# A change to a kernel

A Trainium2 kernel in raw Bass. Each change is traced through the code before it is run; then its result is given, and at the end why.

## The inputs

From the reference program:

~~~python
D_MODEL = 1024
BATCH = 1
SEQ = 512
DEPTH = 1
N_META = 16
D_CONV_GRP = D_MODEL
CONV_WIDTH = 3
CONV_HEADS = 8
SSD_HEADS = 16
SSD_HEAD_DIM = 64
D_SSD = SSD_HEADS * SSD_HEAD_DIM
SSD_GROUPS = 4
D_STATE = 128
SSD_CONV = 4
CHUNK = 128
D_MIX = D_CONV_GRP + D_SSD
SSD_XBC = D_SSD + 2 * SSD_GROUPS * D_STATE
D_IN_PROJ = 3 * D_CONV_GRP + D_SSD + SSD_XBC + SSD_HEADS
N_EXPERTS = 32
TOP_K = 4
D_FF = D_MODEL
SWIGLU_ALPHA = 1.702
SWIGLU_LIMIT = 7.0
MOE_BLOCK = 128
EPS = 1e-5
kernel_name = "hymba_conv_ssd_moe_layer"
_drawn_inputs = setup_inputs
def setup_inputs(seed: int = 0) -> dict:
    key = jax.random.key(seed)
    ks = jax.random.split(key, 24)
    f32 = jnp.float32
    nrm = lambda k, shp, s: jax.random.normal(k, shp, f32) * s
    dt = jnp.exp(jax.random.uniform(ks[9], (DEPTH, SSD_HEADS), f32)
                 * (jnp.log(0.1) - jnp.log(0.001)) + jnp.log(0.001))
    return {
        "x": nrm(ks[0], (BATCH, SEQ, D_MODEL), 1.0),
        "meta_tokens": nrm(ks[1], (N_META, D_MODEL), 1.0),
        "norm_mix_w": 1.0 + nrm(ks[2], (DEPTH, D_MODEL), 0.02),
        "w_in": nrm(ks[3], (DEPTH, D_MODEL, D_IN_PROJ), D_MODEL ** -0.5),
        "conv_short_w": nrm(ks[4], (DEPTH, CONV_WIDTH, D_CONV_GRP), CONV_WIDTH ** -0.5),
        "conv_norm_w": 1.0 + nrm(ks[5], (DEPTH, D_CONV_GRP), 0.02),
        "ssd_conv_w": nrm(ks[6], (DEPTH, SSD_CONV, SSD_XBC), SSD_CONV ** -0.5),
        "ssd_conv_b": nrm(ks[7], (DEPTH, SSD_XBC), 0.01),
        "ssd_dt_bias": dt + jnp.log(-jnp.expm1(-dt)),
        "ssd_a_log": jnp.log(jax.random.uniform(ks[8], (DEPTH, SSD_HEADS), f32, 1.0, 16.0)),
        "ssd_d": 1.0 + nrm(ks[10], (DEPTH, SSD_HEADS), 0.1),
        "ssd_norm_w": 1.0 + nrm(ks[11], (DEPTH, D_SSD), 0.02),
        "w_out": nrm(ks[12], (DEPTH, D_MIX, D_MODEL), D_MIX ** -0.5),
        "norm_ffn_w": 1.0 + nrm(ks[13], (DEPTH, D_MODEL), 0.02),
        "router_w": nrm(ks[14], (DEPTH, D_MODEL, N_EXPERTS), D_MODEL ** -0.5),
        "router_b": nrm(ks[15], (DEPTH, N_EXPERTS), 0.01),
        "w_gate_up": nrm(ks[16], (DEPTH, N_EXPERTS, D_MODEL, 2 * D_FF), D_MODEL ** -0.5),
        "b_gate_up": nrm(ks[17], (DEPTH, N_EXPERTS, 2 * D_FF), 0.01),
        "w_down": nrm(ks[18], (DEPTH, N_EXPERTS, D_FF, D_MODEL), D_FF ** -0.5),
        "b_down": nrm(ks[19], (DEPTH, N_EXPERTS, D_MODEL), 0.01),
        "norm_final_w": 1.0 + nrm(ks[20], (D_MODEL,), 0.02),
    }
def setup_inputs(seed=0):
    import zlib
    import numpy as np
    out = dict(_drawn_inputs(seed))
    spreads = {}
    factors = {'b_gate_up': 8.0, 'b_down': 8.0, 'norm_final_w': 2.946}
    for name, (base, spread) in spreads.items():
        noise = np.random.default_rng([zlib.crc32(name.encode()), seed]).standard_normal(out[name].shape)
        drawn = base * np.exp(spread * noise) if base else spread * noise
        out[name] = __import__('jax').numpy.asarray(drawn.astype(out[name].dtype))
    for name, factor in factors.items():
        out[name] = (out[name] * factor).astype(out[name].dtype)
    return out
~~~

## The kernel

This version passes the check below. Parts that the changes do not touch are left out, as marked.

~~~python
from contextlib import ExitStack
import numpy as np
import concourse.bass as bass
from concourse import mybir
F32 = mybir.dt.float32
F32R = mybir.dt.float32r
BF16 = mybir.dt.bfloat16
I32 = mybir.dt.int32
U32 = mybir.dt.uint32
ALU = mybir.AluOpType
ACT = mybir.ActivationFunctionType
AX_X = mybir.AxisListType.X
ds = bass.ds
P = 128
D = 1024
KC = D // P
META = 16
SEQ = 512
LEN = META + SEQ
TT = SEQ // P
HEADS, HD = 16, 64
GROUPS = 4
PER_GROUP = HEADS // GROUPS
XBC_TILES = 16
EXPERTS, TOPK = 32, 4
EPS = 1e-5
ALPHA, LIMIT = 1.702, 7.0
BLOCK = 96
BLOCKS_MAX = -(-SEQ // BLOCK)
CAPACITY = BLOCKS_MAX * BLOCK
LIST = 2 * EXPERTS
PAD = 4096
# ... lines 33 to 44 stand in the diff
PAR = {}
_n = 0
# ... lines 47 to 51 left out
class Steps:
    def __init__(self, eng, sem):
        self.eng, self.sem, self.before, self.n = eng, sem, 0, 0
    def done(self, ins):
        ins.then_inc(self.sem, 1)
        self.n += 1
    def settled(self):
        self.eng.wait_ge(self.sem, self.before + self.n)
    def enter(self, i, per):
        self.start, self.per = self.before + self.n, per
        self.before, self.n = i * per + self.start, 0
    def leave(self, times):
        assert self.n == self.per, (self.n, self.per)
        self.before, self.n = self.start + self.per * times, 0
def build(nc, xT_d, xrow_d, par_d, wdt_d, win_d, wout_d, rows_d, rw_d, rb_d, moe_d, bgu_d, bd_d, out_d):
    ctx = ExitStack()
    with ctx:
        def sem(name):
            return ctx.enter_context(nc.semaphore(name))
        def sb(name, shape, dt=F32):
            return ctx.enter_context(nc.sbuf_tensor(name, shape, dt))
        acs_d = nc.dram_tensor("acs_scratch", [TT, HEADS, P], F32).ap()
        n2_d = nc.dram_tensor("n2_scratch", [SEQ, D], F32).ap()
        table_d = nc.dram_tensor("slot_table", [EXPERTS * CAPACITY, 2], I32).ap()
# ... lines 76 to 91 stand in the diff
        with nc.sbuf_tensor("reg_tq", [P, 2 * 532 + 2 * LEN], F32) as reg_tq:
            pass
# ... lines 94 to 100 stand in the diff
            if len(shape) == 2:
                v = v.rearrange("p (a b) -> p a b", a=shape[0])
            if len(shape) == 3:
                v = v.rearrange("p (a b c) -> p a b c", a=shape[0], b=shape[1])
            return v
# ... lines 106 to 122 left out
        z_sb = view(reg_v, 0, 2, SEQ)
        sq_odd = view(reg_t, 0, 2, 532)
        score = view(ring, 4 * PIECE, HEADS, P)
# ... lines 126 to 157 stand in the diff
        wdt = sb("wdt", [P, KC * HEADS])
        dtk = sb("dtk", [P, (TT + 1) * 80])
        dec = sb("dec", [P, HEADS])
        ident = sb("ident", [P, P])
# ... lines 162 to 185 left out
        blocks = sb("blocks", [P, 2 * LIST + 6], I32)
        idx_next = sb("idx_next", [P, 2], I32)
# ... lines 188 to 197 stand in the diff
        nh_ready, nl_ready = sem("nh_ready"), sem("nl_ready")
        wh_ready, wl_ready = sem("wh_ready"), sem("wl_ready")
        rs_raw, rs_root = sem("rs_raw"), sem("rs_root")
        tile_done, free_a, free_b = sem("tile_done"), sem("free_a"), sem("free_b")
# ... lines 202 to 212 left out
        yz_ready, group_done, ys_ready = sem("yz_ready"), sem("group_done"), sem("ys_ready")
# ... lines 214 to 217 left out
        n2T_done, n2T_ready, logit_done, top_ready, gate_e, m_ready = (
# ... lines 219 to 233 stand in the diff
        yk_in, o_sum, o_ms, o_ready, out_out = (
# ... lines 235 to 240 left out
        B_TILES, B_USES = 6, 8
        TD_B = XBC_TILES
        TD_C = TD_B + B_USES * TT
        WT_B = XBC_TILES
        WT_C = WT_B + B_TILES * TT
        FREE_C = 1 + XBC_TILES // 2 + 4 * TT
        FREE0 = 1 + XBC_TILES // 2
# ... lines 248 to 260 stand in the diff
            return par[:, ds(PAR[name] + at, n)]
        block = ctx.enter_context(nc.Block())
        @block.sync
        def _(sp):
# ... lines 265 to 268 left out
            sp.dma_start(slot(0)[:, 0:KC * 256], win_d[0]).then_inc(w_in[0], 16)
            sp.dma_start(wdt[:, :], wdt_d).then_inc(par_in, 16)
            sp.dma_start(slot(1)[:, 0:KC * 256], win_d[1]).then_inc(w_in[1], 16)
            sp.dma_start(rw[:, :], rw_d).then_inc(router_in, 16)
            sp.dma_start(rb[:, :], rb_d).then_inc(router_in, 16)
            def hold(sem, value):
                sp.wait_ge(sem, value)
                sp.sem_inc(sp_passed, 1)
            with sp.Fori(1, A_ITER) as i:
                for s in range(2):
                    hold(wl_ready, i * A_TILES - 1 + s)
                    sp.dma_start(slot(s)[:, 0:KC * 256], win_d[ds(2 * i + s, 1)]).then_inc(w_in[s], 16)
# ... lines 281 to 295 left out
            sp.dma_start(acs_d.rearrange("c h l -> h c l"),
                         t2[0:HEADS, META:LEN].rearrange("h (c l) -> h c l", c=TT)).then_inc(acs_out, 16)
# ... lines 298 to 300 left out
            for s in range(4):
                if s < 3:
                    sp.wait_ge(wl_ready, WT_B + B_TILES * (TT - 1) + 4 + s)
                sp.dma_start(slot(s)[:, 0:KC * 256], win_d[8 + 3 * TT + s]).then_inc(w_in[s], 16)
            sp.wait_ge(y_done, TT)
            def wout(r, s):
                sp.dma_start(slot(s)[:, 0:2 * D], wout_d[r]).then_inc(w_in[s], 16)
# ... lines 308 to 312 left out
            sp.wait_ge(y_free, TT)
# ... lines 314 to 326 stand in the diff
                if m + 2 < TT:
                    sp.dma_start(x_res[:, m % 2, :], xrow_d[(m + 2) * P:(m + 3) * P, :]).then_inc(x_res_in[m % 2], 16)
                if m == 2:
                    for n in range(8):
# ... lines 331 to 333 left out
                        else:
                            q = n % SLOTS
                            sp.dma_start(slot(q), moe_d[0, q]).then_inc(w_in[q], 16)
            sp.wait_ge(list_ready, 1)
            sp.dma_start(list_d, more_i[0:EXPERTS, 0:2]).then_inc(list_out, 16)
# ... lines 339 to 364 stand in the diff
                    sp.wait_ge(o_sum, m - 2)
                rows = yk_d[0:DUMP].rearrange("(k t) d -> t k d", k=TOPK)[m * P:(m + 1) * P]
                if 0 < m < TT - 1:
                    sp.dma_start(yk[:, m % 3 * TOPK:(m % 3 + 1) * TOPK, :], rows).then_inc(yk_in[m % 3], 16)
                else:
                    for hf in range(2):
                        sp.dma_start(yk[:, 2 * hf:2 * hf + 2, :], rows[:, 2 * hf:2 * hf + 2, :]
                                     ).then_inc(yk_in[0] if hf == 0 else yk_half[m // (TT - 1)], 16)
# ... lines 373 to 377 left out
        def _(pool):
# ... lines 379 to 409 left out
            def hold(*waits):
                for sem, value in waits:
                    pool.wait_ge(sem, value)
                pool.sem_inc(pool_passed, 1)
# ... lines 414 to 430 left out
            pool.wait_ge(table_out, 16 * TT * TOPK)
            for s in n2_out:
                pool.wait_ge(s, 16 * TT // 2)
            def gather():
                g.indirect_dma_start(out=xg[0:BLOCK, :], out_offset=None, in_=n2_d,
                                     in_offset=bass.IndirectOffsetOnAxis(ap=idx_next[0:BLOCK, 0:1].bitcast(U32), axis=0),
                                     bounds_check=SEQ - 1, oob_is_err=False).then_inc(x_in, 16)
            def scatter():
                g.indirect_dma_start(out=yk_d, in_=y_sb[0:BLOCK, :], in_offset=None,
                                     out_offset=bass.IndirectOffsetOnAxis(ap=idx_prev[0:BLOCK, 1:2].bitcast(U32), axis=0),
                                     bounds_check=DUMP + BLOCK - 1, oob_is_err=False).then_inc(y_out, 16)
            pool.dma_start(idx_next[0:BLOCK, :], table_d[0:BLOCK, :]).then_inc(idx_in, 16)
            pool.wait_ge(idx_in, 16)
# ... lines 444 to 476 stand in the diff
            hold((y_out, n_blocks * 16 + 16))
        @block.scalar
        def _(act):
# ... lines 480 to 489 left out
            for c in range(KC):
                act.wait_ge(norm_ready, c + 1)
                a.copy(n_hi[:, c, :], nT[:, c, :]).then_inc(nh_ready, 1)
            def split(n, done, s, t, here=None):
                if here is not None:
                    act.wait_ge(w_in[s], here)
                if done is not None:
                    act.wait_ge(tile_done, done)
                a.copy(w_hi[:, n % 2, :], slot(s)[:, t * KC * P:(t + 1) * KC * P]).then_inc(wh_ready, 1)
# ... lines 499 to 507 left out
            for c in range(TT + 1):
                lo, hi = (0, META) if c == 0 else (META + (c - 1) * P, META + c * P)
# ... lines 510 to 567 left out
            for k in range(KC):
# ... lines 569 to 583 left out
                if g >= 2:
                    act.wait_ge(ys_ready, 2 * g - 2)
# ... lines 586 to 589 left out
            def root(m):
                act.wait_ge(h2_ready, m + 1)
                a.activation(junk, h2[:, m, :], ACT.Square, accum_out=small[:, m:m + 1]).then_inc(h2_ss, 1)
                act.wait_ge(rs_raw, GROUPS + 1 + m)
                a.activation(small[:, m:m + 1], small[:, m:m + 1], ACT.Sqrt).then_inc(rs_root, 1)
            def route(m):
                act.wait_ge(n2T_done, m + 1)
                act.wait_ge(logit_done, m)
                a.copy(n2T.rearrange("p c t -> p (c t)"),
                       bank[:, 2 * m:2 * m + 2, :].rearrange("p a b -> p (a b)")).then_inc(n2T_ready, 1)
# ... lines 600 to 611 stand in the diff
            route(1)
# ... lines 613 to 658 stand in the diff
                act.wait_ge(o_sum, m + 1)
                a.activation(junk, o_sb[m], ACT.Square, accum_out=small[:, m:m + 1]).then_inc(h2_ss, 1)
# ... lines 661 to 663 left out
        def _(dve):
# ... lines 665 to 667 left out
            def rooted(base=None):
                roots[0] += 1
                dve.wait_ge(rs_root, roots[0] if base is None else base)
# ... lines 671 to 673 left out
            for hf in range(2):
                v.tensor_scalar(t1[:, hf * HALF:(hf + 1) * HALF], pair(hf, 0, HALF), 1.0 / D, EPS, ALU.mult, ALU.add
                                ).then_inc(free[hf], 1)
# ... lines 677 to 708 left out
            for c in range(TT + 1):
                lo, hi = (0, META) if c == 0 else (META + (c - 1) * P, META + c * P)
# ... lines 711 to 737 left out
            v.tensor_tensor(xw[0:META, :, :], bank[0:META, 4:6, :].rearrange("p a (h d) -> p (a h) d", d=HD),
                            dtk[0:META, 32:48].unsqueeze(2).to_broadcast([META, HEADS, HD]), ALU.mult).then_inc(meta_x, 1)
            dve.wait_ge(meta_done, 1)
            v.tensor_copy(state.rearrange("p h d -> p (h d)"),
# ... lines 742 to 749 stand in the diff
                    return i * 4 + FREE0 + n
# ... lines 751 to 756 left out
                def head_norms(i, gated=None):
# ... lines 758 to 763 left out
                    for t in range(2):
                        yc = y_turns[:, ds(i * 2 + t, 1), :].rearrange("p o l -> p (o l)")
                        v.scalar_tensor_tensor(yc, yc, par[:, ds(i * 2 + (t + PAR["conv_norm"] - 2), 1)],
                                               sqb[:, t, 0:SEQ], ALU.mult, ALU.mult).then_inc(yc_ready, 1)
# ... lines 768 to 879 left out
            def choose(m):
# ... lines 881 to 898 left out
                v.tensor_copy(m_bf[:, m * EXPERTS:(m + 1) * EXPERTS], logit).then_inc(m_ready, 1)
# ... lines 900 to 902 left out
                gm = gates[:, m * TOPK:(m + 1) * TOPK]
                steps.done(v.tensor_scalar(gm, gm, small[:, 6:7], None, ALU.mult))
            def place(m):
# ... lines 906 to 908 left out
                steps.done(v.tensor_tensor(picked, onehot[:, m * TOPK:(m + 1) * TOPK, :],
                                           posb[:, m, :].unsqueeze(1).to_broadcast([P, TOPK, EXPERTS]), ALU.mult))
                steps.settled()
                pm = pos_f[:, m * TOPK:(m + 1) * TOPK]
# ... lines 913 to 922 stand in the diff
            place(0)
# ... lines 924 to 951 left out
            for k in range(TOPK):
                for m in range(TT):
# ... lines 954 to 956 left out
                    else:
                        ins = v.scalar_tensor_tensor(gm[:, m, :], onehot[:, c, :], gates[:, c:c + 1], gm[:, m, :],
                                                     ALU.mult, ALU.add)
# ... lines 960 to 1008 stand in the diff
                b = 2 * (m % 2)
                v.tensor_tensor(h2[:, m, :], h2[:, m, :], bank[:, b:b + 2, :].rearrange("p a b -> p (a b)"), ALU.add
# ... lines 1011 to 1038 left out
        def _(pe):
            mm = nc.tensor.matmul
# ... lines 1041 to 1071 left out
            for c in range(TT + 1):
                lo, hi = (0, META) if c == 0 else (META + (c - 1) * P, META + c * P)
# ... lines 1074 to 1089 left out
            with pe.Fori(0, TT) as i:
# ... lines 1091 to 1128 left out
                for t in range(2):
                    pe.wait_ge(sq_ready, i * 2 + (KC + 1 + t))
                    pe.wait_ge(free[t], i * 4 + FREE0 + 3)
                    mm(pair(t, 0, SEQ), ones[:, :], sqb[:, t, 0:SEQ], start=True, stop=True).then_inc(tile_done, 1)
# ... lines 1133 to 1139 left out
            for k in range(KC):
# ... lines 1141 to 1143 left out
                pe.wait_ge(free[k % 2], FREE_C + k // 2)
                for c in range(KC):
# ... lines 1146 to 1154 stand in the diff
            pe.wait_ge(state_ready, TT + 1)
# ... lines 1156 to 1164 left out
            def wout_here(r):
                pe.wait_ge(w_in[WOUT_SLOT[r]], 16 * WOUT_USE[r])
# ... lines 1167 to 1229 left out
            pe.sem_inc(out_done, 1)
# ... lines 1231 to 1233 left out
            def x_transposes(n):
                pe.wait_ge(x_in, n * 16)
                for c in range(KC):
                    ins = nc.tensor.transpose(bank[:, 6 + c // 4, (c % 4) * BLOCK:(c % 4 + 1) * BLOCK],
                                              xg[0:BLOCK, c * P:(c + 1) * P], ident[0:BLOCK, 0:BLOCK])
                ins.then_inc(xtr_done, 1)
            pe.wait_ge(gm_ready, 1)
            for m in range(TT):
                ins = nc.tensor.transpose(bank[0:EXPERTS, 5, m * P:(m + 1) * P], gm[:, m, :], ident[:, :])
            ins.then_inc(gmT_done, 1)
# ... lines 1244 to 1305 stand in the diff
            for m in range(TT):
# ... lines 1307 to 1312 left out
def kernel(**inputs):
# ... lines 1314 to 1334 left out
    w_in = a["w_in"][0]
# ... lines 1336 to 1340 left out
    win = np.stack([tiled(np.concatenate([w_in[:, m:m + P], w_in[:, n:n + P]], axis=1)) for m, n in pairs])
# ... lines 1342 to 1357 stand in the diff
    args = [nc.dram_tensor(k, x.shape, mybir.dt.from_np(x.dtype), kind="ExternalInput").ap() for k, x in arrays.items()]
    out = nc.dram_tensor("out_0", (SEQ, D), F32, kind="ExternalOutput").ap()
# ... lines 1360 to 1362 left out
~~~

## The check

Each version is built for the chip and then run in the instruction-level simulator with its race detector on. The run must end, and the outputs must be finite and agree with the reference within bounds. A version can fail by a data race, a semaphore race, a deadlock, NaN or inf, wrong values, a read of memory that it has not written, or a refusal by the build. The simulator fills memory that was never written with NaN and refuses most reads of bytes that still belong to an earlier tile.

## Change 1, to the kernel above

~~~diff
--- before.py
+++ after.py
@@ -33,12 +33,13 @@
 GU, DN = 8, 4
 PIECE = KC * 256
 PIECES = GU + DN
-BUFFERS = 3
-POOL_PIECES = (5, 10)
-N_POOL = len(POOL_PIECES)
-N_DVE = PIECES - N_POOL
+LANES, LANE = 4, 32
+OWN = 384
+BANK_FF = OWN // 2
+SHARED = 128
+Y_OWN, Y_SHARED = 768, 256
+DUMP = TOPK * SEQ
 FF_HALF = 512
-DUMP = TOPK * SEQ
 SLOTS = 6
 HALF = LEN // 2
 CHALF = (SEQ + 4) // 2
@@ -76,16 +77,19 @@
         list_d = nc.dram_tensor("block_list", [EXPERTS, 2], I32).ap()
         yk_d = nc.dram_tensor("expert_rows", [DUMP + BLOCK, D], F32).ap()
         ring = sb("ring", [P, SLOTS * PIECE])
-        reg_a = sb("reg_a", [P, XBC_TILES * LEN])
+        with nc.sbuf_tensor("reg_a", [P, XBC_TILES * LEN], F32) as reg_a:
+            pass
+        late_a = sb("late_a", [P, 7360])
+        bias_t = sb("bias_t", [P, XBC_TILES * LEN - 7360], F32R)
         with nc.sbuf_tensor("reg_vcs", [P, (2 + 2 * KC) * SEQ], F32) as reg_vcs:
             pass
-        moe_r = sb("moe_r", [P, 3200], F32R)
-        moe_f = sb("moe_f", [P, (2 + 2 * KC) * SEQ - 3200])
+        moe_f = sb("moe_f", [P, 9088])
+        sel = sb("sel", [P, P], F32R)
         reg_v, reg_cs = reg_vcs[:, 0:2 * SEQ], reg_vcs[:, 2 * SEQ:]
-        n_hi = sb("n_hi", [P, KC, LEN], F32R)
-        n_lo = sb("n_lo", [P, KC, LEN], F32R)
-        w_hi = sb("w_hi", [P, 2, KC * P], F32R)
-        w_lo = sb("w_lo", [P, 2, KC * P], F32R)
+        with (nc.sbuf_tensor("n_hi", [P, KC, LEN], F32R) as n_hi, nc.sbuf_tensor("n_lo", [P, KC, LEN], F32R) as n_lo,
+              nc.sbuf_tensor("w_hi", [P, 2, KC * P], F32R) as w_hi, nc.sbuf_tensor("w_lo", [P, 2, KC * P], F32R) as w_lo):
+            pass
+        ring2 = sb("ring2", [P, 2 * KC * LEN + 4 * KC * P])
         reg_k = sb("reg_k", [P, XBC_TILES * P])
         reg_x = sb("reg_x", [P, 2 * D])
         reg_b = sb("reg_b", [P, 2 * D])
@@ -94,7 +98,7 @@
         bias_r = sb("bias_r", [P, 2 * 532 + 2 * LEN], F32R)
         reg_t, reg_q = reg_tq[:, 0:2 * 532], reg_tq[:, 2 * 532:]
         def slot(s):
-            return ring[:, s * PIECE:(s + 1) * PIECE]
+            return ring[:, s * PIECE:(s + 1) * PIECE] if s < SLOTS else ring2[:, (s - SLOTS) * PIECE:(s - SLOTS + 1) * PIECE]
         def view(region, at, *shape):
             n = int(np.prod(shape))
             v = region[:, at:at + n]
@@ -126,32 +130,30 @@
         acs_b = view(ring, 5 * PIECE, HEADS, P)
         pk, t1, t2, t3 = (view(reg_cs, LEN * (KC + n), LEN) for n in range(4))
         pad_tile = view(reg_cs, LEN * (KC + 4), EXPERTS * CAPACITY * 2 // P).bitcast(I32)
-        h2 = view(reg_a, 0, TT, D)
+        h2 = view(late_a, 0, TT, D)
         w_ffn, w_fin = view(reg_k, 0, D), view(reg_k, D, D)
         x_res = view(reg_x, 0, 2, D)
         n2b = view(reg_b, 0, 2, D)
         n2T = view(reg_v, 0, KC, P)
-        junk = view(reg_a, 7360, D)
-        onehot = view(reg_a, 4096, TT * TOPK, EXPERTS)
-        posb = view(reg_a, 4608, TT, EXPERTS)
-        picked = view(reg_a, 4736, TOPK, EXPERTS)
-        logit = view(reg_a, 4864, EXPERTS)
-        flag = view(reg_a, 4928, EXPERTS, BLOCKS_MAX - 1)
-        cum = view(reg_a, 5120, EXPERTS * (BLOCKS_MAX - 1))
-        hit = view(reg_a, 5312, EXPERTS * (BLOCKS_MAX - 1))
-        hit2 = view(reg_a, 5504, EXPERTS * (BLOCKS_MAX - 1))
-        gm = view(reg_a, 5696, TT, EXPERTS)
-        b_down = view(reg_a, 5824, D)
-        gT = view(reg_a, 6848, TT, P)
-        xg = view(moe_f, 0, D)
+        junk = view(late_a, 5824, D)
+        onehot = view(late_a, 4096, TT * TOPK, EXPERTS)
+        posb = view(late_a, 4608, TT, EXPERTS)
+        picked = view(late_a, 4736, TOPK, EXPERTS)
+        logit = view(late_a, 4864, EXPERTS)
+        flag = view(late_a, 4928, EXPERTS, BLOCKS_MAX - 1)
+        cum = view(late_a, 5120, EXPERTS * (BLOCKS_MAX - 1))
+        hit = view(late_a, 5312, EXPERTS * (BLOCKS_MAX - 1))
+        hit2 = view(late_a, 5504, EXPERTS * (BLOCKS_MAX - 1))
+        gm = view(late_a, 5696, TT, EXPERTS)
+        b_down = view(reg_x, 0, D)
+        gT = view(late_a, 6848, TT, P)
+        xg = view(moe_f, 5120, D)
         y_sb = view(moe_f, 1024, D)
-        glu, sig, lin, actv = (view(moe_f, 2048 + n * FF_HALF, FF_HALF) for n in range(4))
-        x_hi, x_lo, act_hi, act_lo = (view(moe_r, n * KC * BLOCK, KC, BLOCK) for n in range(4))
-        sel = view(moe_r, 4 * KC * BLOCK, BLOCK)
-        bias_raw = reg_tq[0:64, 0:2 * D]
-        bias_hl = bias_r[0:64, 0:2 * D]
-        parts = [[t[:, :, :].rearrange("p c l -> p (c l)") for t in pair_] for pair_ in ((n_hi, w_hi), (n_lo, w_lo))]
-        wp_hi, wp_lo = ([part[0][:, 0:2 * D], part[0][:, 2 * D:4 * D], part[1][:, 0:2 * D]] for part in parts)
+        xT = view(moe_f, 2048, KC, BLOCK)
+        actT = [view(moe_f, 2816 + n * OWN, 3, P) for n in range(2)]
+        glu, sig, lin, actv = (view(moe_f, 3584 + n * OWN, 2, BANK_FF) for n in range(4))
+        N_BIAS = 4 * 2 * BANK_FF
+        bias_raw = reg_tq[:, 0:N_BIAS]
         yk = view(ring, 0, 3 * TOPK, D)
         o_sb = [view(r, n * D, D) for r in (reg_b, reg_x) for n in range(2)]
         par = sb("par", [P, PAR_W])
@@ -188,10 +190,11 @@
         idx_now = sb("idx_now", [P, 2], I32)
         idx_prev = sb("idx_prev", [P, 2], I32)
         sel_of = sb("sel_of", [P, EXPERTS])
+        sel_lane = sb("sel_lane", [P, P])
         bank = ctx.enter_context(nc.psum_tensor("bank", [P, 8, 512], F32))
         xT_in = [sem(f"xT_in{n}") for n in range(4)]
         par_in, rows_in, router_in = sem("par_in"), sem("rows_in"), sem("router_in")
-        w_in = [sem(f"w_in{s}") for s in range(SLOTS)]
+        w_in = [sem(f"w_in{s}") for s in range(PIECES)]
         consts = sem("consts")
         table_filled, acs_out, acs_in = sem("table_filled"), sem("acs_out"), sem("acs_in")
         sq_ready, sq_used, norm_ready = sem("sq_ready"), sem("sq_used"), sem("norm_ready")
@@ -219,15 +222,13 @@
             sem("n2T_done"), sem("n2T_ready"), sem("logit_done"), sem("top_ready"), sem("gate_e"), sem("m_ready"))
         rank_done, pos_ready, table_out, list_ready, list_out, list_in = (
             sem("rank_done"), sem("pos_ready"), sem("table_out"), sem("list_ready"), sem("list_out"), sem("list_in"))
-        idx_in, idx_moved, x_in, xtr_done, xh_ready, xT_ready = (
-            sem("idx_in"), sem("idx_moved"), sem("x_in"), sem("xtr_done"), sem("xh_ready"), sem("xT_ready"))
-        sel_base, sel_ready, bias_in, bias_temp, bias_ready = (
-            sem("sel_base"), sem("sel_ready"), sem("bias_in"), sem("bias_temp"), sem("bias_ready"))
-        hi_ready, lo_dve, lo_pool, hi_used, piece_used = (
-            sem("hi_ready"), sem("lo_dve"), sem("lo_pool"), sem("hi_used"), sem("piece_used"))
-        gu_free, glu_ready, sig_ready, act_ready = (
-            sem("gu_free"), sem("glu_ready"), sem("sig_ready"), sem("act_ready"))
-        atr_done, ah_ready, al_ready = sem("atr_done"), sem("ah_ready"), sem("al_ready")
+        idx_in, idx_moved, x_in, xtr_done, xT_ready = (
+            sem("idx_in"), sem("idx_moved"), sem("x_in"), sem("xtr_done"), sem("xT_ready"))
+        sel_ready, bias_in, bias_high, bias_ready = (
+            sem("sel_ready"), sem("bias_in"), sem("bias_high"), sem("bias_ready"))
+        piece_used, gu_free, glu_ready, sig_ready, act_ready = (
+            sem("piece_used"), sem("gu_free"), sem("glu_ready"), sem("sig_ready"), sem("act_ready"))
+        atr_done, actT_ready = sem("atr_done"), sem("actT_ready")
         y_ready, y_out, y_room = sem("y_ready"), sem("y_out"), sem("y_room")
         bd_in, gm_ready, gmT_done, gmT_ready, bias_done, bias_added = (
             sem("bd_in"), sem("gm_ready"), sem("gmT_done"), sem("gmT_ready"), sem("bias_done"), sem("bias_added"))
@@ -248,13 +249,9 @@
         WOUT_SLOT = [4, 5, 0, 1, 2, 3, 4, 5]
         WOUT_USE = [1, 1, 10, 10, 6, 2, 2, 2]
         LAST_TILE = [2, 3, 4, 5, 6, 7, 0, 1]
-        HELD = [11, 11, 6, 2, 2, 2]
+        HELD = [11, 11, 6, 2, 2, 2] + [0] * (PIECES - SLOTS)
         Z_AT = [(0, 0), (1, 0), (0, 1), (1, 1), (2, 0), (2, 1), (3, 0), (3, 1)]
         Z_USE = [9, 9, 5, 1]
-        def dve_count(q):
-            return sum(n not in POOL_PIECES for n in range(q + 1))
-        def pool_count(q):
-            return sum(n in POOL_PIECES for n in range(q + 1))
         def pair(k, hf, n):
             return bank[:, 2 * (k % 2) + hf, 0:n]
         def col(name, at, n=1):
@@ -314,13 +311,14 @@
             sp.dma_start(reg_k[:, :], rows_d).then_inc(rows_in, 16)
             for m in range(2):
                 sp.dma_start(x_res[:, m, :], xrow_d[m * P:(m + 1) * P, :]).then_inc(x_res_in[m], 16)
-            sp.dma_start(b_down[0:EXPERTS, :], bd_d).then_inc(bd_in, 16)
-            sp.wait_ge(ys_ready, 2 * GROUPS)
-            for n in range(2):
-                sp.dma_start(bias_raw[n * EXPERTS:(n + 1) * EXPERTS, :], bgu_d).then_inc(bias_in, 16)
             for r in (6, 7):
                 sp.wait_ge(wout_used, r - 5)
                 wout(r, WOUT_SLOT[r])
+            sp.wait_ge(ys_ready, 2 * GROUPS)
+            sp.dma_start(bias_raw, bgu_d).then_inc(bias_in, 16)
+            sp.wait_ge(tile_done, TD_C + KC)
+            for q in range(SLOTS, PIECES):
+                sp.dma_start(slot(q), moe_d[0, q]).then_inc(w_in[q], 16)
             for m in range(TT):
                 sp.wait_ge(n2_ready, m + 1)
                 sp.dma_start(n2_d[m * P:(m + 1) * P, :], n2b[:, m % 2, :]).then_inc(n2_out[m % 2], 16)
@@ -339,26 +337,20 @@
             sp.wait_ge(list_out, 16)
             sp.dma_start(blocks[0:1, 2 * EXPERTS:2 * LIST],
                          list_d.rearrange("(o q) t -> o (q t)", o=1)).then_inc(list_in, 16)
-            def pieces(j, e, first):
-                for q in range(first, PIECES):
-                    back, before = (j, q - SLOTS) if q >= SLOTS else (j - 1, q + PIECES - SLOTS)
-                    if before in POOL_PIECES:
-                        hold(lo_pool, back * N_POOL + pool_count(before))
-                    else:
-                        hold(lo_dve, back * N_DVE + dve_count(before))
-                    sp.dma_start(slot(q % SLOTS), moe_d[ds(e, 1), q].rearrange("o p w -> (o p) w")
-                                 ).then_inc(w_in[q % SLOTS], 16)
-            pieces(0, 0, SLOTS)
+            def pieces(j, e):
+                for q in range(PIECES):
+                    hold(piece_used, j * PIECES + (q + 1 - PIECES))
+                    sp.dma_start(slot(q), moe_d[ds(e, 1), q].rearrange("o p w -> (o p) w")).then_inc(w_in[q], 16)
             with sp.Fori(1, EXPERTS) as j:
-                pieces(j, j, 0)
+                pieces(j, j)
             sp.wait_ge(list_in, 16)
             n_blocks = sp.value_load(blocks[0:1, 2 * LIST + 4:2 * LIST + 5], min_val=EXPERTS, max_val=LIST - 1)
             with sp.If(n_blocks > EXPERTS):
                 with sp.Fori(EXPERTS, n_blocks) as j:
                     e = sp.value_load(blocks[0:1, ds(2 * j + 1, 1)], min_val=0, max_val=EXPERTS - 1)
-                    pieces(j, e, 0)
-            hold(lo_dve, n_blocks * N_DVE)
-            hold(lo_pool, n_blocks * N_POOL)
+                    pieces(j, e)
+            hold(piece_used, n_blocks * PIECES)
+            sp.dma_start(b_down[0:EXPERTS, :], bd_d).then_inc(bd_in, 16)
             hold(y_out, n_blocks * 16 + 16)
             for m in range(TT):
                 if m >= 3:
@@ -444,33 +436,22 @@
             gather()
             pool.wait_ge(list_in, 16)
             n_blocks = pool.value_load(blocks[0:1, 2 * LIST + 4:2 * LIST + 5], min_val=EXPERTS, max_val=LIST - 1)
-            pool.wait_ge(sel_base, 1)
-            g.tensor_copy(sel[0:64, :], sel_of[0:64, 0:1].to_broadcast([64, BLOCK])).then_inc(sel_ready, 1)
             pool.wait_ge(x_in, 16)
             steps.done(g.tensor_copy(idx_now[0:BLOCK, :], idx_next[0:BLOCK, :]))
             steps.settled()
             pool.sem_inc(y_room, 1)
             with pool.Fori(0, n_blocks) as j:
-                def low(q):
-                    hold((hi_ready, j * PIECES + q + 1), (piece_used, j * PIECES + q + 1))
-                    g.tensor_tensor(wp_lo[q % BUFFERS], slot(q % SLOTS), wp_hi[q % BUFFERS].bitcast(F32), ALU.subtract
-                                    ).then_inc(lo_pool, 1)
                 base = pool.value_load(blocks[0:1, ds(2 * j + 2, 1)], min_val=0, max_val=EXPERTS * CAPACITY - BLOCK)
                 pool.dma_start(idx_next[0:BLOCK, :], table_d[ds(base, BLOCK), :]).then_inc(idx_in, 16)
                 hold((idx_in, j * 16 + 32), (xtr_done, j + 1))
                 gather()
                 hold((y_ready, j + 1))
                 scatter()
-                hold((hi_used, j * PIECES + BUFFERS + 1))
-                e = pool.value_load(blocks[0:1, ds(2 * j + 3, 1)], min_val=0, max_val=EXPERTS - 1)
-                g.tensor_copy(sel[0:64, :], sel_of[0:64, ds(e, 1)].to_broadcast([64, BLOCK])).then_inc(sel_ready, 1)
                 hold((y_out, j * 16 + 16), (x_in, j * 16 + 32))
                 pool.sem_inc(y_room, 1)
                 g.tensor_copy(idx_prev[0:BLOCK, :], idx_now[0:BLOCK, :]).then_inc(idx_moved, 1)
                 hold((idx_moved, j * 2 + 1))
                 g.tensor_copy(idx_now[0:BLOCK, :], idx_next[0:BLOCK, :]).then_inc(idx_moved, 1)
-                for q in POOL_PIECES:
-                    low(q)
                 hold((idx_moved, j * 2 + 2))
             hold((y_ready, n_blocks + 1))
             scatter()
@@ -600,12 +581,21 @@
                 act.wait_ge(top_ready, m + 1)
                 a.activation(gates[:, m * TOPK:(m + 1) * TOPK], top[:, 0:TOPK], ACT.Exp, bias=small[:, 4:5],
                              accum_out=small[:, 5:6]).then_inc(gate_e, 1)
-            act.wait_ge(bias_in, 32)
-            act.wait_ge(piece_used, BUFFERS)
-            a.copy(wp_hi[0][0:64, :], bias_raw).then_inc(bias_temp, 1)
-            act.wait_ge(bias_temp, 1)
-            a.copy(bias_hl[0:EXPERTS, :], wp_hi[0][0:EXPERTS, :].bitcast(F32)).then_inc(bias_ready, 1)
+            act.wait_ge(bias_in, 16)
+            for n in range(LANES):
+                rows = slice(n * EXPERTS, (n + 1) * EXPERTS)
+                if n % 2 == 0:
+                    a.copy(bias_r[rows, 0:N_BIAS], bias_raw[rows, :]).then_inc(bias_ready, 1)
+            def bias_rest(half):
+                cols = slice(half * (N_BIAS // 2), (half + 1) * (N_BIAS // 2))
+                if half:
+                    act.wait_ge(bias_ready, 4)
+                for n in (1, 3):
+                    rows = slice(n * EXPERTS, (n + 1) * EXPERTS)
+                    a.copy(bias_t[rows, 0:N_BIAS // 2], bias_raw[rows, cols]).then_inc(bias_high, 1)
+            bias_rest(0)
             root(0)
+            bias_rest(1)
             root(1)
             route(0)
             root(2)
@@ -613,46 +603,25 @@
             route(2)
             root(3)
             route(3)
-            def x_transposed(n):
-                act.wait_ge(xtr_done, n)
-                a.copy(x_hi.rearrange("p (a c) t -> p a (c t)", a=2), bank[:, 6:8, 0:4 * BLOCK]).then_inc(xh_ready, 1)
-            def y_evict(count):
-                act.wait_ge(piece_used, count * PIECES - PIECES + BUFFERS)
-                act.wait_ge(y_room, count)
-                a.copy(y_sb[0:BLOCK, :], bank[0:BLOCK, 4:6, :].rearrange("p a b -> p (a b)")).then_inc(y_ready, 1)
             act.wait_ge(gmT_done, 1)
             a.copy(gT[0:EXPERTS].rearrange("p m t -> p (m t)"), bank[0:EXPERTS, 5, :]).then_inc(gmT_ready, 1)
-            x_transposed(1)
+            def y_evict(count):
+                act.wait_ge(piece_used, count * PIECES - PIECES)
+                act.wait_ge(y_room, count)
+                y = bank[:, 4:6, :].rearrange("p a b -> p (a b)")
+                for t in range(3):
+                    a.copy(y_sb[t * LANE:(t + 1) * LANE, Y_OWN:], y[3 * LANE:, t * Y_SHARED:(t + 1) * Y_SHARED])
+                a.copy(y_sb[0:BLOCK, 0:Y_OWN], y[0:BLOCK, 0:Y_OWN]).then_inc(y_ready, 1)
             act.wait_ge(list_in, 16)
             n_blocks = act.value_load(blocks[0:1, 2 * LIST + 4:2 * LIST + 5], min_val=EXPERTS, max_val=LIST - 1)
+            act.sem_inc(piece_used, 1)
             with act.Fori(0, n_blocks) as j:
-                def high(q):
-                    act.wait_ge(w_in[q % SLOTS], j * 32 + 16 * (HELD[q % SLOTS] + 1 + q // SLOTS))
-                    act.wait_ge(piece_used, j * PIECES + q + 1)
-                    a.copy(wp_hi[q % BUFFERS], slot(q % SLOTS)).then_inc(hi_ready, 1)
-                def gate(h):
+                y_evict(j + 1)
+                for h in range(2):
                     act.wait_ge(glu_ready, j * 2 + h + 1)
-                    a.activation(sig[0:BLOCK, :], glu[0:BLOCK, :], ACT.Sigmoid, scale=ALPHA).then_inc(sig_ready, 1)
-                def act_transposed(h):
+                    a.activation(sig, glu, ACT.Sigmoid, scale=ALPHA).then_inc(sig_ready, 1)
                     act.wait_ge(atr_done, j * 2 + h + 1)
-                    a.copy(act_hi[:, 4 * h:4 * h + 4, :].rearrange("p c t -> p (c t)"), bank[:, 6 + h, 0:4 * BLOCK]
-                           ).then_inc(ah_ready, 1)
-                high(0)
-                high(1)
-                y_evict(j + 1)
-                for q in range(2, 6):
-                    high(q)
-                gate(0)
-                high(6)
-                high(7)
-                act_transposed(0)
-                high(8)
-                high(9)
-                gate(1)
-                high(10)
-                act_transposed(1)
-                high(11)
-                x_transposed(j + 2)
+                    a.copy(actT[h].rearrange("p c t -> p (c t)"), bank[:, 6 + h, 0:OWN]).then_inc(actT_ready, 1)
             y_evict(n_blocks + 1)
             a.activation(small[:, 7:8], ones[:, 0:1], ACT.Sqrt).then_inc(rs_root, 1)
             for m in range(TT):
@@ -742,8 +711,11 @@
                           bank[:, 4:6, :].rearrange("p a b -> p (a b)")).then_inc(state_ready, 1)
             dve.wait_ge(table_filled, 16)
             dve.wait_ge(consts, 12)
-            v.tensor_tensor(sel_of[0:64, :], ident[0:64, 0:EXPERTS], ident[0:64, EXPERTS:2 * EXPERTS], ALU.add
-                            ).then_inc(sel_base, 1)
+            steps.done(v.tensor_reduce(sel_of[:, :], ident[:, :].rearrange("p (a e) -> p e a", a=LANES), AX_X, ALU.add))
+            steps.done(v.memset(sel_lane[:, :], 0.0))
+            steps.settled()
+            steps.done(v.memset(sel_lane[0:2 * EXPERTS, 0:3 * LANE], 1.0))
+            steps.done(v.memset(sel_lane[2 * EXPERTS:, 3 * LANE:], 1.0))
             with dve.Fori(0, TT) as i:
                 steps.enter(i, 12)
                 def freed(n):
@@ -913,10 +885,16 @@
                 steps.done(v.tensor_reduce(pm, picked, AX_X, ALU.add))
                 steps.settled()
                 v.tensor_copy(pos_i[:, m * TOPK:(m + 1) * TOPK], pm).then_inc(pos_ready, 1)
-            dve.wait_ge(bias_temp, 1)
-            v.tensor_tensor(bias_hl[EXPERTS:64, :], bias_raw[EXPERTS:64, :], wp_hi[0][EXPERTS:64, :].bitcast(F32),
-                            ALU.subtract).then_inc(bias_ready, 1)
+            def bias_low(half):
+                cols = slice(half * (N_BIAS // 2), (half + 1) * (N_BIAS // 2))
+                for n in range(2):
+                    rows = slice((2 * n + 1) * EXPERTS, (2 * n + 2) * EXPERTS)
+                    dve.wait_ge(bias_high, 2 * half + n + 1)
+                    v.tensor_tensor(bias_r[rows, cols], bias_raw[rows, cols], bias_t[rows, 0:N_BIAS // 2].bitcast(F32),
+                                    ALU.subtract).then_inc(bias_ready, 1)
+            bias_low(0)
             residual(0)
+            bias_low(1)
             residual(1)
             choose(0)
             residual(2)
@@ -960,49 +938,34 @@
                 steps.done(ins)
                 steps.settled()
             dve.sem_inc(gm_ready, 1)
-            def x_low(n):
-                dve.wait_ge(xh_ready, n)
-                v.tensor_tensor(x_lo.rearrange("p (a c) t -> p a (c t)", a=2), bank[:, 6:8, 0:4 * BLOCK],
-                                x_hi.rearrange("p (a c) t -> p a (c t)", a=2).bitcast(F32), ALU.subtract
-                                ).then_inc(xT_ready, 1)
+            def choose_bias(e):
+                v.tensor_scalar(sel[:, :], sel_lane[:, :], sel_of[:, ds(e, 1)], None, ALU.mult).then_inc(sel_ready, 1)
+            def x_transposed(n):
+                dve.wait_ge(xtr_done, n)
+                v.tensor_copy(xT.rearrange("p (a c) t -> p a (c t)", a=2), bank[:, 6:8, 0:4 * BLOCK]).then_inc(xT_ready, 1)
             dve.sem_inc(gu_free, 2)
-            x_low(1)
+            steps.settled()
+            choose_bias(0)
+            x_transposed(1)
             dve.wait_ge(list_in, 16)
             n_blocks = dve.value_load(blocks[0:1, 2 * LIST + 4:2 * LIST + 5], min_val=EXPERTS, max_val=LIST - 1)
             with dve.Fori(0, n_blocks) as j:
                 steps.enter(j, 2)
-                def low(q):
-                    dve.wait_ge(hi_ready, j * PIECES + q + 1)
-                    dve.wait_ge(piece_used, j * PIECES + q + 1)
-                    v.tensor_tensor(wp_lo[q % BUFFERS], slot(q % SLOTS), wp_hi[q % BUFFERS].bitcast(F32), ALU.subtract
-                                    ).then_inc(lo_dve, 1)
                 def swiglu(h):
-                    dve.wait_ge(piece_used, j * PIECES + 4 * h + 4 + BUFFERS)
-                    v.tensor_scalar(glu[0:BLOCK, :], bank[0:BLOCK, 2 * h, :], LIMIT, None, ALU.min).then_inc(glu_ready, 1)
-                    v.tensor_scalar(lin[0:BLOCK, :], bank[0:BLOCK, 2 * h + 1, :], -LIMIT, LIMIT, ALU.max, ALU.min
-                                    ).then_inc(gu_free, 1)
+                    dve.wait_ge(piece_used, j * PIECES + 4 * h + 5)
+                    gate, up = (bank[:, 2 * h:2 * h + 2, n * BANK_FF:(n + 1) * BANK_FF] for n in range(2))
+                    v.tensor_scalar(glu, gate, LIMIT, None, ALU.min).then_inc(glu_ready, 1)
+                    v.tensor_scalar(lin, up, -LIMIT, LIMIT, ALU.max, ALU.min).then_inc(gu_free, 1)
                     dve.wait_ge(gu_free, j * 2 + h + 3)
-                    steps.done(v.scalar_tensor_tensor(lin[0:BLOCK, :], lin[0:BLOCK, :], 1.0, glu[0:BLOCK, :],
-                                                      ALU.add, ALU.mult))
+                    steps.done(v.scalar_tensor_tensor(lin, lin, 1.0, glu, ALU.add, ALU.mult))
                     steps.settled()
                     dve.wait_ge(sig_ready, j * 2 + h + 1)
-                    v.tensor_tensor(actv[0:BLOCK, :], lin[0:BLOCK, :], sig[0:BLOCK, :], ALU.mult).then_inc(act_ready, 1)
-                def act_low(h):
-                    dve.wait_ge(ah_ready, j * 2 + h + 1)
-                    v.tensor_tensor(act_lo[:, 4 * h:4 * h + 4, :].rearrange("p c t -> p (c t)"), bank[:, 6 + h, 0:4 * BLOCK],
-                                    act_hi[:, 4 * h:4 * h + 4, :].rearrange("p c t -> p (c t)").bitcast(F32),
-                                    ALU.subtract).then_inc(al_ready, 1)
-                for q in range(5):
-                    low(q)
+                    v.tensor_tensor(actv, lin, sig, ALU.mult).then_inc(act_ready, 1)
                 swiglu(0)
-                low(6)
-                act_low(0)
-                for q in range(7, 10):
-                    low(q)
+                e = dve.value_load(blocks[0:1, ds(2 * j + 3, 1)], min_val=0, max_val=EXPERTS - 1)
+                choose_bias(e)
                 swiglu(1)
-                act_low(1)
-                low(11)
-                x_low(j + 2)
+                x_transposed(j + 2)
                 steps.leave(n_blocks)
             for m in range(TT):
                 dve.wait_ge(bias_done, m + 1)
@@ -1146,9 +1109,6 @@
                     ins = mm3(pair(k, 0, SEQ), k, c, META, SEQ)
                 ins.then_inc(tile_done, 1)
             group_squares(2)
-            pe.wait_ge(tile_done, TD_C + KC)
-            pe.sem_inc(hi_used, BUFFERS)
-            pe.sem_inc(piece_used, BUFFERS)
             pe.wait_ge(free_a, FREE_C + 4)
             pe.wait_ge(free_b, FREE_C + 4)
             pe.wait_ge(y_free, TT)
@@ -1244,62 +1204,68 @@
             pe.wait_ge(list_in, 16)
             n_blocks = pe.value_load(blocks[0:1, 2 * LIST + 4:2 * LIST + 5], min_val=EXPERTS, max_val=LIST - 1)
             x_transposes(1)
-            pe.wait_ge(bias_ready, 2)
+            pe.wait_ge(bias_ready, 6)
             with pe.Fori(0, n_blocks) as j:
-                def products(q, x, w, u, stop):
-                    for hf in range(2):
-                        if q < GU:
-                            c, out = q % 4 * 2 + u, bank[0:BLOCK, q // 4 * 2 + hf, :]
-                            first = False
-                        else:
-                            c, out = (q - GU) * 2 + u, bank[0:BLOCK, 4 + hf, :]
-                            first = c == 0 and x is act_hi and w is wp_hi
-                        ins = mm(out, x[:, c, :], w[q % BUFFERS][:, u * D + hf * 512:u * D + (hf + 1) * 512],
-                                 start=first, stop=stop)
+                def gate_up(q, u):
+                    h, c = q // 4, q % 4 * 2 + u
+                    w = slot(q)[:, u * D:(u + 1) * D]
+                    shared = w[:, 2 * OWN:].rearrange("p (g f) -> p g f", g=2)
+                    last = c == KC - 1
+                    for k in range(2):
+                        for t in range(3):
+                            mm(bank[t * LANE:(t + 1) * LANE, 2 * h + k, 0:OWN], xT[:, c, t * LANE:(t + 1) * LANE],
+                               w[:, k * OWN:(k + 1) * OWN], start=False, stop=last, skip_group_check=True)
+                        out = bank[3 * LANE:, 2 * h + k, 0:OWN].rearrange("p (g f) -> p g f", g=2)
+                        for t in range(3):
+                            lo, hi = max(t * SHARED, k * BANK_FF), min((t + 1) * SHARED, (k + 1) * BANK_FF)
+                            if lo < hi:
+                                ins = mm(out[:, :, lo - k * BANK_FF:hi - k * BANK_FF], xT[:, c, t * LANE:(t + 1) * LANE],
+                                         shared[:, :, lo - t * SHARED:hi - t * SHARED], start=False, stop=last,
+                                         skip_group_check=True)
                     return ins
-                def piece(q, between=None):
-                    hi, lo = (x_hi, x_lo) if q < GU else (act_hi, act_lo)
-                    pe.wait_ge(hi_ready, j * PIECES + q + 1)
+                def down(q, u):
+                    h, c = (q - GU) // 2, (q - GU) % 2 * 2 + u
+                    w = slot(q)[:, u * D:(u + 1) * D]
+                    first, last = q == GU and u == 0, q == PIECES - 1 and u == 1
+                    def act(t):
+                        return actT[h][:, c, t * LANE:(t + 1) * LANE] if c < 3 else actT[h][:, t, 3 * LANE:]
+                    for k, (lo, hi) in enumerate(((0, 512), (512, Y_OWN))):
+                        for t in range(3):
+                            mm(bank[t * LANE:(t + 1) * LANE, 4 + k, 0:hi - lo], act(t), w[:, lo:hi],
+                               start=first, stop=last, skip_group_check=True)
+                        for t in ((0, 1), (2,))[k]:
+                            ins = mm(bank[3 * LANE:, 4 + k, t % 2 * Y_SHARED:(t % 2 + 1) * Y_SHARED], act(t), w[:, Y_OWN:],
+                                     start=first and t != 1, stop=last, skip_group_check=True)
+                    return ins
+                def piece(q):
+                    pe.wait_ge(w_in[q], j * 16 + 16 * (HELD[q] + 1))
                     for u in range(2):
-                        products(q, hi, wp_hi, u, False)
-                        ins = products(q, lo, wp_hi, u, False)
-                        if u == 0 and between is not None:
-                            between()
-                    ins.then_inc(hi_used, 1)
-                    if q in POOL_PIECES:
-                        pe.wait_ge(lo_pool, j * N_POOL + pool_count(q))
-                    else:
-                        pe.wait_ge(lo_dve, j * N_DVE + dve_count(q))
-                    for u in range(2):
-                        ins = products(q, hi, wp_lo, u, q in (3, 7, 11) and u == 1)
+                        ins = gate_up(q, u) if q < GU else down(q, u)
                     ins.then_inc(piece_used, 1)
-                    return ins
                 def act_transposes(h):
                     pe.wait_ge(act_ready, j * 2 + h + 1)
-                    for c in range(4):
-                        ins = nc.tensor.transpose(bank[:, 6 + h, c * BLOCK:(c + 1) * BLOCK],
-                                                  actv[0:BLOCK, c * P:(c + 1) * P], ident[0:BLOCK, 0:BLOCK])
+                    for c in range(3):
+                        ins = nc.tensor.transpose(bank[:, 6 + h, c * P:(c + 1) * P],
+                                                  actv.rearrange("p a f -> p (a f)")[:, c * P:(c + 1) * P], ident[:, :])
                     ins.then_inc(atr_done, 1)
                 pe.wait_ge(xT_ready, j + 1)
                 pe.wait_ge(sel_ready, j + 1)
                 pe.wait_ge(gu_free, j * 2 + 2)
                 for b in range(4):
-                    h, hf = b // 2, b % 2
-                    mm(bank[0:BLOCK, b, :], sel[0:64, :], bias_hl[:, hf * D + h * 512:hf * D + (h + 1) * 512],
-                       start=True, stop=False)
-                for q in range(4):
-                    piece(q)
-                for q in range(4, 6):
+                    mm(bank[:, b, 0:OWN], sel[:, :], bias_r[:, b * OWN:(b + 1) * OWN], start=True, stop=False,
+                       skip_group_check=True)
+                for q in range(6):
                     piece(q)
                 act_transposes(0)
-                for q in range(6, 8):
-                    piece(q)
-                pe.wait_ge(al_ready, j * 2 + 1)
+                piece(6)
+                piece(7)
+                pe.wait_ge(actT_ready, j * 2 + 1)
                 piece(8)
-                piece(9, lambda: act_transposes(1))
-                pe.wait_ge(al_ready, j * 2 + 2)
+                piece(9)
+                act_transposes(1)
+                x_transposes(j + 2)
+                pe.wait_ge(actT_ready, j * 2 + 2)
                 piece(10)
-                x_transposes(j + 2)
                 piece(11)
             pe.wait_ge(gmT_ready, 1)
             pe.wait_ge(bd_in, 16)
@@ -1342,16 +1308,25 @@
     wdt = chunks(w_in[:, 6 * D:6 * D + HEADS]).reshape(P, -1)
     wout = a["w_out"][0].reshape(8, 2, P, D).transpose(0, 2, 1, 3).reshape(8, P, 2 * D)
     rows = np.broadcast_to(np.concatenate([a["norm_ffn_w"][0], a["norm_final_w"]]), (P, 2 * D))
+    def lanes(w):
+        g = w.reshape(w.shape[:-1] + (2, 2, FF_HALF)).swapaxes(-3, -2)
+        parts = [g[..., 0:BANK_FF], g[..., BANK_FF:OWN], g[..., OWN:]]
+        return [x.reshape(x.shape[:-2] + (-1,)) for x in parts]
     moe = np.zeros((EXPERTS, PIECES, P, PIECE), np.float32)
-    wgu = a["w_gate_up"][0].reshape(EXPERTS, 4, 2, P, 2, 2, 512)
-    moe[:, :GU].reshape(EXPERTS, 2, 4, P, 2, 2, 512)[...] = wgu.transpose(0, 5, 1, 3, 2, 4, 6)
+    wgu = np.concatenate(lanes(a["w_gate_up"][0]), axis=-1).reshape(EXPERTS, 4, 2, P, 2, D)
+    moe[:, :GU].reshape(EXPERTS, 2, 4, P, 2, D)[...] = wgu.transpose(0, 4, 1, 3, 2, 5)
     wdn = a["w_down"][0].reshape(EXPERTS, DN, 2, P, D)
     moe[:, GU:].reshape(EXPERTS, DN, P, 2, D)[...] = wdn.transpose(0, 1, 3, 2, 4)
+    own0, own1, shared = lanes(a["b_gate_up"][0])
+    own = np.stack([own0, own1], axis=2).reshape(EXPERTS, -1)
+    turns = np.tile(shared.reshape(EXPERTS, 2, 2, 1, SHARED), (1, 1, 1, 3, 1)).reshape(EXPERTS, 2, 2, 2, BANK_FF)
+    turns = turns.swapaxes(2, 3).reshape(EXPERTS, -1)
+    bgu = np.concatenate([own, own, turns, turns], axis=0)
     arrays = {
         "xT": chunks(tokens.T), "xrow": x, "par": par, "wdt": wdt, "w_in": win, "w_out": wout, "rows": rows,
         "router_w": chunks(a["router_w"][0]).reshape(P, -1),
         "router_b": np.broadcast_to(a["router_b"][0], (P, EXPERTS)), "moe": moe,
-        "b_gate_up": a["b_gate_up"][0], "b_down": a["b_down"][0],
+        "b_gate_up": bgu, "b_down": a["b_down"][0],
     }
     arrays = {f"in_{k}": np.ascontiguousarray(x) for k, x in arrays.items()}
     nc = bacc.Bacc("TRN2", target_bir_lowering=False, num_devices=1)
~~~

### Trace

1. The diff, in order.
 - Constants: `BUFFERS`, `POOL_PIECES` and `N_DVE` go; `LANES`, `LANE`, `OWN`, `BANK_FF`, `SHARED` and `Y_OWN` come.
 - SBUF: `reg_a` becomes `late_a` + `bias_t`; `n_hi/n_lo/w_hi/w_lo` are overlaid by `ring2`; `moe_r` shrinks to `sel`; `b_down` moves to `reg_x`.
 - Semaphores: `w_in` grows to 12; `piece_used` takes over from `lo_dve`, `lo_pool` and `hi_used`.
 - SP: the bias load moves after wout 6 and 7, pieces 6..11 are preloaded, `pieces` holds on `piece_used`, and `b_down` loads after the blocks.
 - Pool: the `sel` and low-part work goes.
 - ACT: new bias split, `y_evict` in lanes, `act.sem_inc(piece_used, 1)`, and `actT` copies.
 - DVE: `sel_of`, `sel_lane`, `bias_low`, `choose_bias`, `x_transposed` and a new `swiglu` wait.
 - PE: both initial `sem_inc` calls go; fp32 lane matmuls go into banks 0..5.
 - Host: the gate/up weights are reordered and the bias becomes 128 rows.

2. Does `ring2` fit and overlay finished data? It has 2*8*528 + 4*1024 = 12544 columns, and six pieces take 6*2048 = 12288. The former four tensors total the same 12544. SP waits `tile_done, TD_C + KC`, the same count that PE formerly waited on before those regions were reused. The printed z loop increments `tile_done` once per k, after the reads of `n_*` and `w_*`. The size closes, and the reuse closes on the printed count. Lines inside `group_squares` are left out.

3. Bias bytes. `reg_a` had 16*528 = 8448 columns. `late_a` takes 7360 and `bias_t` takes 1088. `N_BIAS` = 4*2*192 = 1536, and half of it is 768, which fits `bias_t`. `bias_raw` and `bias_r` name the same bytes. Rows of lanes 0 and 2 are copied in place; rows of lanes 1 and 3 are written as raw minus rounded. Can `bias_rest(1)` overwrite `bias_t` too early? ACT waits `bias_ready` 4: two from its own copies and two from `bias_low(0)`. `bias_low(1)` needs `bias_high` 3, which comes after that wait, so exactly four increments exist. Two engines increment this semaphore, but the threshold needs all of them. PE's wait for 6 is again the total. This closes.

4. `b_down` in `reg_x`: `x_res` is read by the residual adds, long before the last block's PE work. The load follows `hold(piece_used, n_blocks * PIECES)`, and the bias matmuls wait `bd_in`. `gT` ends at 6848+512 = 7360, exactly the end of `late_a`. `junk` at 5824..6848 is clear of both `gm` and `gT`.

5. Weight arrival. Piece q of block 0 needs `16 * (HELD[q] + 1)`. For q = 0 that is 16*12 = 192. For q = 6, HELD is 0 and the wait is 16, met by the preload. Each later block adds 16 per slot, matching `j * 16`. The thresholds agree, provided no load of block j+1 is issued before PE has passed its wait in block j. That depends on `piece_used`.

6. Who increments `piece_used`? PE does it with `ins.then_inc(piece_used, 1)` once per piece. ACT adds `act.sem_inc(piece_used, 1)` once before its loop. Formerly PE made both the initial increments and the later ones, so one engine's order covered all. Now two engines contribute.
 Does anything order ACT's increment with PE's first? ACT's comes after `list_in`. PE's first comes after `list_in`, `bias_ready` 6, `w_in`, `xT_ready`, `sel_ready` and `gu_free`. None of those stands for ACT's increment, and `gmT_ready` is waited on by PE only after the loop. They are unordered.

7. Can a waiter tell them apart? SP, j = 1, q = 0: `hold(piece_used, 1*12 + (0 + 1 - 12))` waits for 1. PE's piece 0 gives 1, but so does ACT's increment alone. Either meets the wait. DVE, j = 0, h = 0 waits for 5: ACT plus pieces 0..3, or pieces 0..4 without ACT, since pieces 4 and 5 do not wait for `swiglu(0)`. This is a wait that different increments can meet.

8. Do the thresholds account for the extra unit? With ACT's unit, piece q of block j-1 completes at 1 + (j-1)*12 + q + 1. SP waits for (j-1)*12 + q + 1, one less.
 - First trip: SP may start `moe_d[1, 0]` into `slot(0)` while PE has not read block 0's piece 0. Its completion adds 16 to `w_in[0]`, possibly before PE passes its wait for 192, so that increment is also unordered with a wait.
 - Middle, j = 10, q = 5: the wait is 114, the count with 113 pieces done. Piece index 113 (block 9, q = 5) is still in use.
 - Last: `n_blocks * PIECES` is met with piece 11 outstanding.

9. `y_evict(j + 1)` waits `j * 12`. For j = 1 that is 12 = ACT's 1 plus 11 pieces, so piece 11 may still be writing banks 4 and 5 while ACT reads them. The Trainium skill's PSUM page says that two engines on one bank and quadrant at once raise a collision. Is another wait hiding this? ACT has already passed `atr_done` for h = 1, which comes before pieces 10 and 11. `y_room` comes from Pool and does not follow piece 11. It stays open. Only `swiglu`'s `4 * h + 5` matches a count offset by one.

10. Remaining places. The bias matmuls have `start=True` over 128 partitions and columns 0..383, so later lane matmuls with `start=False` add onto set bits. In `down`, the shared lane writes bank 4 with t = 0 (start) and t = 1 (no start) on disjoint columns. By the Trainium skill's PSUM page the first clears the quadrant's bits for the bank, and the second overwrites. Bank 5 uses t = 2 with start. The lane starts 0, 32, 64 and 96 are legal column tiles. Slices `3 * LANE:` run 96..127 and match 32 rows.

11. Weighing. The root is the second incrementer of `piece_used`. On every schedule ACT's and PE's increments are unordered, and SP's first hold for 1 admits either; the `w_in[0]` increment that follows is then also unordered with PE's wait. The early overwrite of `slot(0)` and the read of banks 4 and 5 are data races flowing from that same ambiguity and are close rivals for the first report. The forecast is a semaphore race, with a data race as the next most likely report.

Verdict before the run: it fails with a semaphore race (chance of passing: 3 in 100).

### Result

The version failed with a data race.

~~~text
RaceCondition: Single-core race (core 0)
READ(ring) without proper synchronization with prior op WRITE(ring) that updates w_in0 to 208, but this READ only waited on w_in0 >= 192. The prior op is SDMA packets on HWDGE queue of SP (qSPDynamicHW) engines 0,1,2,3,4,5,6,7,8,9,10,11,12,13,14,15 (#71 on engine 0).
Prior Instruction I-231 :  SP DMACopy out=[dt.float32@ring_set:[[12288, 128], [1, 2048]], R64[SP_bcreg0_lo:SP_bcreg0_hi]] in=[dt.float32@in_moe_set:R[SP_tmp_229][[2048, 128], [1, 2048]], R64[SP_bcreg0_lo:SP_bcreg0_hi]] queue=qSPDynamicHW mode=Copy oob_is_err=True cce_op=AluOpType.bypass single_packet=False ant_dge_precooked=True  update:S[w_in0]+=16
Current Instruction I-3471 :  PE Matmult wait:S[w_in0]>=R[PE_tmp_3468] out=[dt.float32@bank_set:[[4096, 32], [1, 384]]] in=[dt.float32@ring_set:[[12288, 128], [1, 384]], dt.float32@moe_f_set+2048:[[9088, 128], [1, 32]]] start_tensor_calc=False stop_tensor_calc=False tile_size=(128, 32) tile_position=(0, 0) 
~~~

## Trying a fix

Step 8 found this, from step 6's extra unit: SP's I-231 is the load of `moe_d[1, 0]` that raises `w_in0` to 208, while PE's I-3471 waited for 192. Without ACT's unit, PE alone counts; `swiglu` then needs `4 * h + 4`.

~~~diff
--- before.py
+++ after.py
@@ -615,5 +615,4 @@
             act.wait_ge(list_in, 16)
             n_blocks = act.value_load(blocks[0:1, 2 * LIST + 4:2 * LIST + 5], min_val=EXPERTS, max_val=LIST - 1)
-            act.sem_inc(piece_used, 1)
             with act.Fori(0, n_blocks) as j:
                 y_evict(j + 1)
@@ -953,5 +952,5 @@
                 steps.enter(j, 2)
                 def swiglu(h):
-                    dve.wait_ge(piece_used, j * PIECES + 4 * h + 5)
+                    dve.wait_ge(piece_used, j * PIECES + 4 * h + 4)
                     gate, up = (bank[:, 2 * h:2 * h + 2, n * BANK_FF:(n + 1) * BANK_FF] for n in range(2))
                     v.tensor_scalar(glu, gate, LIMIT, None, ALU.min).then_inc(glu_ready, 1)
@@ -1264,6 +1263,6 @@
                 piece(9)
                 act_transposes(1)
+                pe.wait_ge(actT_ready, j * 2 + 2)
                 x_transposes(j + 2)
-                pe.wait_ge(actT_ready, j * 2 + 2)
                 piece(10)
                 piece(11)
~~~

`piece_used` now counts finished pieces only, so SP and `y_evict` wait for the right ones. A second fault would show next: `x_transposes(j + 2)` writes bank 7 before ACT has copied `act_transposes(1)` out of it, so it now follows `actT_ready`. ACT's copy needs neither pieces 10 and 11 nor the new transposes, so no cycle arises. Left-out lines and untested numerics are the remaining risk. Chance of passing: 85 in 100.

The patched version passed the check.

The pass confirms the three hunks together; none was run alone, and the patched version was not run on a chip. Dropping ACT's unit makes SP's holds and `y_evict` count finished pieces, so it cures the overwrite. The forecast's bank 7 fault rests on the printed lines; no run reported it. Its cure gives up the overlap of `x_transposes(j + 2)` with ACT's second `actT` copy. `swiglu` would also be safe at `4 * h + 5`, because pieces 4 and 8 do not wait for `swiglu(0)` and `swiglu(1)` respectively; "needs" was too strong for that hunk.

## Why change 1 failed

The deciding rule is arithmetic from the code: with one extra unit in the counter, "n pieces used" is n + 1. Before the change, SP held on `lo_dve` or `lo_pool`, whose operations read the slot themselves and followed ACT's copy through `hi_ready`; PE did not read `slot(q)`, and `y_evict` added `BUFFERS` for the starting units.

A chip could be harmed: the Trainium skill's DMA page says that DMA engines do not wait on semaphores and that any wait happens on the issuing sequencer before dispatch, and SP's wait for 1 does not order this write after the read. Which bytes would change is not run.

The trace in hindsight. Step 8 derived the reported overwrite, and even the pair on `w_in[0]`. Step 11 kept the overwrite as a data race, but it forecast a semaphore race for the report and named the second incrementer as the root. Its claim that ACT's and PE's increments are unordered holds only for PE's first six: piece 6 follows `act_transposes(0)`, whose `act_ready` follows ACT's `sig_ready`, which comes after ACT's unit. The root is the uncounted unit: the same unit given by PE, with the same thresholds, would still let SP through at 1. Step 3 had already accepted two engines on `bias_ready`.

No step visited `act_transposes(1)` followed by `x_transposes(j + 2)`. The first fills bank 7 for ACT's `a.copy(actT[h]...)`; the second writes banks 6 and 7 after waiting only for `x_in`. The wait `actT_ready, j * 2 + 2` comes after it, so by the code a second data race stands there (not run alone). The patched version puts that wait first.

Step 9's `y_evict` race is also real in the code. The patched version removes it by taking ACT's unit out of the count.

To carry over. When a change adds, drops or moves starting units of a progress counter, recompute every threshold on it, and judge the first access let through too early before debating who increments. When transposes share a bank, check that the last copy out is waited for before the next write.
